# A change to a kernel

A Trainium2 kernel in raw Bass. Each change is traced through the code before it is run; then its result is given, and at the end why.

## The inputs

From the reference program:

~~~python
D_MODEL = 1024
BATCH = 1
SEQ = 512
DEPTH = 2
HEAD_DIM = 64
FOX_HEADS = 6
DIFF_HEADS = 4
DIFF_QK_DIM = 32
DIFF_V_DIM = 64
DSA_HEADS = 6
DSA_KV_DIM = 64
IDX_HEADS = 4
IDX_DIM = 64
DSA_TOPK = 256
ROPE_THETA = 500000.0
ROPE_FRACTION = 4
Q_BLOCK = 128
NORM_EPS = 1e-6
FFN_HIDDEN = -(-8 * D_MODEL // (3 * 256)) * 256
MIX_WIDTH = FOX_HEADS * HEAD_DIM + DIFF_HEADS * DIFF_V_DIM + DSA_HEADS * HEAD_DIM
SPLIT_SIZES = (
    FOX_HEADS * HEAD_DIM,
    FOX_HEADS * HEAD_DIM,
    FOX_HEADS * HEAD_DIM,
    FOX_HEADS,
    DIFF_HEADS * 2 * DIFF_QK_DIM,
    DIFF_HEADS * 2 * DIFF_QK_DIM,
    DIFF_HEADS * DIFF_V_DIM,
    DSA_HEADS * HEAD_DIM,
    DSA_KV_DIM,
    DSA_KV_DIM,
    IDX_HEADS * IDX_DIM,
    IDX_DIM,
    IDX_HEADS,
)
IN_WIDTH = sum(SPLIT_SIZES)
DEPTH_2 = 1
CHUNK = 64
LEFT_CHUNKS = 8
BAND = LEFT_CHUNKS + 1
ATTN_HEADS = 8
D_ATTN = ATTN_HEADS * HEAD_DIM
MAX_REL = 256
REL_FUTURE = CHUNK - 1
N_REL = REL_FUTURE + MAX_REL + 1
N_BRANCH = 2
def setup_inputs(seed=0):
    out = dict(first_inputs(seed))
    for name, value in second_inputs(seed + 1).items():
        if name != "x":
            out[name + "_2"] = value
    return out
def setup_inputs(seed=0):
    import zlib
    import numpy as np
    out = dict(_drawn_inputs(seed))
    spreads = {}
    factors = {'fox_qn': 5.565,
     'fox_kn': 5.888,
     'diff_qn': 3.655,
     'diff_kn': 3.068,
     'diff_subln': 3.412,
     'dsa_qn': 8.0,
     'dsa_kn': 5.714,
     'mix_norm_gain_2': 3.372,
     'b_gate_2': 5.967,
     'q_gain_2': 8.0,
     'k_gain_2': 8.0,
     'rel_bias_2': 3.531,
     'ssm_lambda_re_2': 64.0,
     'ssm_lambda_im_2': 3.157,
     'ssm_b_re_2': 3.153,
     'ssm_b_im_2': 3.804,
     'ssm_c_re_2': 3.437,
     'ssm_c_im_2': 3.564,
     'b_glu_2': 26.963,
     'group_bias_2': 35.522,
     'expert_bias_2': 36.451,
     'ffn_norm_gain_2': 5.537}
    for name, (base, spread) in spreads.items():
        noise = np.random.default_rng([zlib.crc32(name.encode()), seed]).standard_normal(out[name].shape)
        drawn = base * np.exp(spread * noise) if base else spread * noise
        out[name] = __import__('jax').numpy.asarray(drawn.astype(out[name].dtype))
    for name, factor in factors.items():
        out[name] = (out[name] * factor).astype(out[name].dtype)
    return out
~~~

## The kernel

This version passes the check below. Parts that the changes do not touch are left out, as marked.

~~~python
import math
from contextlib import ExitStack
import concourse.bass as bass
from concourse import mybir
F32 = mybir.dt.float32
F32R = mybir.dt.float32r
ALU = mybir.AluOpType
ACT = mybir.ActivationFunctionType
AX = mybir.AxisListType.X
P = 128
SEQ = 512
TB = SEQ // P
D = 1024
KD = D // P
# ... lines 15 to 19 left out
HEAD = 64
FOX = 6
DIFF = 4
DIFF_D = 32
DSA = 6
IDX = 4
# ... lines 26 to 29 left out
HID = 256
HB = HID // P
# ... lines 32 to 38 left out
GROUPS, GROUP, STATE = 32, 16, 64
ST = GROUPS * STATE // P
SQT = SSM // P
PER = ST // SQT
MOE_G, MOE_E = 4, 4
EXPERTS = MOE_G * MOE_E
ROUTES = MOE_G + EXPERTS
CHOSEN = 2
SPILLS = (CHOSEN * SEQ - EXPERTS) // P
BLOCKS = EXPERTS + SPILLS
SLOTS = BLOCKS * P
C_ID, C_TRI, C_ONE, C_CHUNK, C_CAUSAL = 0, P, 2 * P, 3 * P, 4 * P
# ... lines 51 to 58 left out
PARAMS = (("fox_qn", HEAD), ("fox_kn", HEAD), ("diff_qn", DIFF_D), ("diff_kn", DIFF_D),
          ("diff_lq1", DIFF_D), ("diff_lk1", DIFF_D), ("diff_lq2", DIFF_D), ("diff_lk2", DIFF_D),
          ("diff_subln", HEAD), ("dsa_qn", HEAD), ("dsa_kn", HEAD), ("fox_fb", FOX))
PAR = {name: sum(n for _, n in PARAMS[:i]) for i, (name, _) in enumerate(PARAMS)}
PAR_COLS = sum(n for _, n in PARAMS)
# ... lines 64 to 71 stand in the diff
        s = ctx.enter_context(self.nc.semaphore(name + self.tag))
        self.to_clear.append(s)
        return s
    def used_sems(self):
        old, self.to_clear = self.to_clear, []
        return old
    def clear(self):
        for s in self.used_sems():
            self.nc.gpsimd.sem_clear(s)
        self.nc.all_engine_barrier()
    to_clear = []
    tag = ""
def chained(engine, sem):
    count = [0]
    def link(ins):
        count[0] += 1
        ins.then_inc(sem, 1)
        engine.wait_ge(sem, count[0])
# ... lines 90 to 106 left out
def transpose_split(core, name, src, hi, lo, tiles, gain=None, gain_dram=None, norm=False, ahead=None, rows=None):
    nc = core.nc
    with ExitStack() as st:
        scratch = [core.sb(f"{name}_squares{t}", [P, D], ctx=st) for t in range(TB)] if norm else None
        gain_row = None
        if rows is not None:
            xs, gain_row, gain_row_dram = rows
# ... lines 114 to 118 left out
        banks = [core.psum(f"{name}_ps{b}", [P, SEQ], st) for b in range(4)]
# ... lines 120 to 122 left out
        rooted = core.sem(f"{name}_rooted", st)
        scaled = core.sem(f"{name}_scaled", st)
        turned = core.sem(f"{name}_turned", st)
# ... lines 126 to 191 left out
                def turn(k, t):
                    last = nc.tensor.transpose(banks[k % 4][:, t * P:(t + 1) * P], xs[:, t, k * P:(k + 1) * P], ident)
                    if t == TB - 1:
                        last.then_inc(turned, 1)
# ... lines 196 to 205 left out
class FirstChunks:
    def __init__(self, core, name, chunk_dram, ctx):
        self.core, self.dram = core, chunk_dram
        self.loaded = [core.sem(f"{name}_chunk_in{c}", ctx) for c in range(2)]
        self.hi_done = core.sem(f"{name}_chunk_hi", ctx)
        self.lo_done = core.sem(f"{name}_chunk_lo", ctx)
# ... lines 212 to 220 left out
class NextNorm:
    def __init__(self, core, name, slots, gain_row, banks, ctx):
        self.core, self.slots, self.gain_row, self.banks = core, slots, gain_row, banks
        self.gain_in, self.squared, self.rooted, self.scaled, self.turned, self.hi_done, self.lo_done = (
            core.sem(f"{name}_{n}", ctx) for n in ("gain_in", "squared", "rooted", "scaled", "turned", "hi_done", "lo_done"))
# ... lines 226 to 236 left out
    def root(self, pool, t):
# ... lines 238 to 249 left out
    def turn(self, pe, t):
        pe.wait_ge(self.scaled, t + 1)
        if t >= 2:
            pe.wait_ge(self.lo_done, 2 * (t - 1))
        for h in range(2):
            for k in range(4):
                col = (4 * h + k) * P
                last = self.core.nc.tensor.transpose(self.banks[2 * (t % 2) + h][:, k * P:(k + 1) * P],
                                                     self.slots[t % 2][:, col:col + P], self.core.const[:, C_ID:C_ID + P])
            last.then_inc(self.turned, 1)
    def hi(self, act, t):
        for h in range(2):
            bank, hi, _ = self.half(t, h)
            act.wait_ge(self.turned, 2 * t + h + 1)
            self.core.nc.scalar.copy(hi, bank).then_inc(self.hi_done, 1)
    def lo(self, dve, t):
        for h in range(2):
            bank, hi, lo = self.half(t, h)
            dve.wait_ge(self.hi_done, 2 * t + h + 1)
            self.core.nc.vector.tensor_tensor(lo, bank, hi.bitcast(F32), ALU.subtract).then_inc(self.lo_done, 1)
class RouteNorm(NextNorm):
    def __init__(self, core, name, slots, gain_row, banks, turned_rows, logit_ps, ctx):
        super().__init__(core, name, slots, gain_row, banks, ctx)
        self.turned_rows, self.logit_ps = turned_rows, logit_ps
        self.weights = core.sb(f"{name}_route", [P, KD, ROUTES], ctx=ctx)
        self.saved = [core.sem(f"{name}_saved{n}", ctx) for n in range(2)]
        self.weights_in, self.summed = (core.sem(f"{name}_{n}", ctx) for n in ("route_in", "summed"))
    def keep_rows(self, sp, t):
        sp.wait_ge(self.scaled, t + 1)
        sp.dma_start(self.core.h_save[t * P:(t + 1) * P, :], self.slots[t % 2]).then_inc(self.saved[t % 2], 16)
# ... lines 280 to 283 left out
    def out(self, act, t):
        for h in range(2):
            act.wait_ge(self.turned, 2 * t + h + 1)
            if t >= 2:
                act.wait_ge(self.summed, t - 1)
            bank = self.banks[2 * (t % 2) + h][:].rearrange("p (k n) -> p k n", n=P)
            self.core.nc.scalar.copy(self.turned_rows[t % 2][:, 4 * h:4 * h + 4, :], bank).then_inc(self.lo_done, 1)
    def logits(self, pe, t):
        pe.wait_ge(self.lo_done, 2 * t + 2)
        if t == 0:
            pe.wait_ge(self.weights_in, 16)
        for k in range(KD):
            last = self.core.nc.tensor.matmul(self.logit_ps[:, t * ROUTES:(t + 1) * ROUTES], self.turned_rows[t % 2][:, k, :],
                                              self.weights[:, k, :], start=k == 0, stop=k == KD - 1)
        last.then_inc(self.summed, 1)
# ... lines 299 to 303 left out
def feed_forward(core, name, groups, w_gate, w_up, w_down, next_chunk, next_gain):
    nc = core.nc
    x, hi, lo = core.x, core.h_hi, core.h_lo
    old = core.used_sems()
    with ExitStack() as st:
# ... lines 309 to 312 left out
        gain_row = core.sb(f"{name}_gain_row", [P, D], ctx=st)
# ... lines 314 to 320 left out
        gate_in, up_in, down_in = (core.sem(f"{name}_{part}_in", st) for part in ("gate", "up", "down"))
# ... lines 322 to 329 left out
        added = core.sem(f"{name}_added", st)
        NT = TB * (D // 512)
        norm = NextNorm(core, f"{name}_norm", [raw_d[:, n, :] for n in range(2)], gain_row[:],
                        [up_ps[m][b] for b in range(HB) for m in range(2)], st)
        first = FirstChunks(core, f"{name}_next", next_chunk, st)
        with nc.Block() as block:
# ... lines 336 to 453 left out
            def _(pe):
# ... lines 455 to 468 left out
                def down(g, s, turns={}):
# ... lines 470 to 490 left out
def bcast(ap, shape):
    return ap.broadcast_to(shape)
MIX_COLS = (IDX * HEAD, 2 * HEAD + HEAD + IDX + FOX, 256, 256, 256, 256, 256, 256, 256, 256, 256)
MIX_IN = len(MIX_COLS)
MIX_WIDTH = 256
MIX_OUT = 4
MIX_CHUNKS = MIX_IN + MIX_OUT
FOXW = HEAD + 2
IDX_W = (IDX + 2) * HEAD
IDX_ALL = IDX_W + IDX + FOX
# ... lines 501 to 507 left out
NORMED = (1, 2, 3, 4, 6, 7, 9, 10)
DENSE = {}
# ... lines 510 to 522 stand in the diff
        return 2 * a, 2 * a + 1, 0, FOXW
    if a < DSA0:
        g, m = divmod(a - DIF0, 4)
        return 2 * FOX + 2 * g, 2 * FOX + 2 * g + 1, DIFF_D * m, DIFF_D * (m + 1)
    p, m = divmod(a - DSA0, 2)
    return (16, 17, 19)[p], 18, HEAD * m, HEAD * (m + 1)
def mixer(core, w, layer):
    nc = core.nc
    par, const, x = core.par, core.const, core.x
    h_hi, h_lo, w_hi, w_lo, w_raw = core.h_hi, core.h_lo, core.w_hi, core.w_lo, core.raw
    old = core.used_sems()
# ... lines 534 to 536 left out
    with ExitStack() as st:
# ... lines 538 to 546 left out
        root = [core.sb(f"mix_root{p}", [P, TB * 8], ctx=st) for p in range(len(NORMED))]
# ... lines 548 to 569 left out
        idx = o_flat[:, 0:TB * IDX_ALL].rearrange("p (t d) -> p t d", t=TB)
# ... lines 571 to 582 left out
        norm = NextNorm(core, "n2", [sqk[:].rearrange("p t d -> p (t d)")[:, n * D:(n + 1) * D] for n in range(2)],
                        fqk[:].rearrange("p t h d -> p (t h d)")[:, 0:D], [s_ps[0], s_ps[1], s_ps[2], t_ps[0]], st)
        hi_done, lo_done = sem("w_hi_done"), sem("w_lo_done")
        summed, evicted = sem("summed"), sem("evicted")
        squared, sq_summed, rooted, normed = sem("squared"), sem("sq_summed"), sem("rooted"), sem("normed")
        idx_ready, idx_turned, idx_out = sem("idx_ready"), sem("idx_turned"), sem("idx_out")
        idx_scored, relued, weighed = sem("idx_scored"), sem("relued"), sem("weighed")
        masked, found, taken = sem("masked"), sem("found"), sem("taken")
        zed, logged, lf_done, c_sum, c_done, ones = (sem(n) for n in ("zed", "logged", "lf_done", "c_sum", "c_done", "ones"))
        unit_turned, unit_out, unit_hi, unit_lo = (sem(n) for n in ("unit_turned", "unit_out", "unit_hi", "unit_lo"))
        scored, maxed, exped, turned = sem("scored"), sem("maxed"), sem("exped"), sem("turned")
# ... lines 594 to 597 left out
        out_summed, added, chain = sem("out_summed"), sem("added"), sem("chain")
# ... lines 599 to 627 left out
        with nc.Block() as block:
# ... lines 629 to 700 left out
            def _(act):
# ... lines 702 to 812 left out
                for n in range(LAST + 1):
# ... lines 814 to 828 left out
                    if n in MIX_AT:
                        m = MIX_AT.index(n)
                        act.wait_ge(mixed, 2 * m + 2)
                        act.wait_ge(sq_summed, len(NORMED))
                        nc.scalar.activation(squares[:, 0:TB * 2 * HEAD].rearrange("p (t m d) -> p t m d", t=TB, d=HEAD),
                                             od[:, :, 4 * m:4 * m + 4:2, :], ACT.Square).then_inc(sub_squared, 1)
                    for c in SPLIT_AT:
                        if 0 <= n - SPLIT_AT[c] < 2:
                            split_hi(c, n - SPLIT_AT[c])
                for t in range(TB):
                    act.wait_ge(added, 8 * (MIX_OUT - 1) + 2 * t + 2)
# ... lines 840 to 842 left out
                norm.hi(act, TB - 1)
# ... lines 844 to 859 stand in the diff
                    return nc.vector.tensor_tensor(x2, x2, t2, ALU.add)
                def sum_squares(p):
                    _, heads, d = group(p)
# ... lines 863 to 887 stand in the diff
                    for i in BLK:
# ... lines 889 to 894 left out
                def weigh(i):
                    for h in range(IDX):
# ... lines 897 to 921 left out
                def store(a):
# ... lines 923 to 931 left out
                    nc.vector.tensor_tensor(dst, o_ps[:].rearrange("p (t d) -> p t d", t=TB),
                                            bcast(inv_sum[:].unsqueeze(2), [P, TB, HEAD]), ALU.mult).then_inc(stored, 1)
# ... lines 934 to 942 left out
                link(nc.vector.tensor_scalar(sub_gain[:], par[:, s0:s0 + HEAD], core.lam_init[:, 1:2], None, ALU.mult))
# ... lines 944 to 958 stand in the diff
                nc.vector.tensor_scalar(fqk[:, :, 0:FOX, HEAD:HEAD + 1], c_of, HEAD ** 0.5, None, ALU.mult).then_inc(c_done, 1)
# ... lines 960 to 962 left out
                dve.wait_ge(weighed, 3 * IDX)
                for i in BLK:
                    diag = top[i][:, i * P:(i + 1) * P]
                    nc.vector.tensor_tensor(diag, diag, const[:, C_ROPE - P:C_ROPE], ALU.add).then_inc(masked, 1)
                dve.wait_ge(masked, 3)
                sum_squares(2)
                for r in range(TOP_EARLY):
# ... lines 970 to 976 stand in the diff
                    if 2 <= n < STEPS + 2 and (n - 2) % TB < 2:
# ... lines 978 to 980 left out
                    if n in TURN_AT:
                        k = TURN_AT[n]
                        dve.wait_ge(ot_hi, k + 1)
                        nc.vector.tensor_tensor(o_lo[:, k, :], bank("ot", k)[:], o_hi[:, k, :].bitcast(F32),
# ... lines 985 to 992 stand in the diff
                    if n == 2 * (TOPK // 8 - TOP_EARLY) + 1:
                        dve.wait_ge(taken, 3 * (TOPK // 8))
                        for i in BLK:
                            nc.vector.tensor_scalar(top[i], top[i], TAKEN_EDGE, NEG, ALU.is_ge, ALU.mult).then_inc(masked, 1)
# ... lines 997 to 1212 left out
CH = 8
W2_COLS = 256
W2_U, W2_Q, W2_K, W2_V, W2_G, W2_GLU, W2_A, W2_S, W2_OUT = (
# ... lines 1216 to 1221 left out
POWERS = CH + 1
# ... lines 1223 to 1226 left out
REL_GLU = {28 + n: n for n in range(SQT)}
# ... lines 1228 to 1235 stand in the diff
    old = core.used_sems()
    HALF = W2_COLS * KD // 2
    with ExitStack() as st:
# ... lines 1239 to 1241 left out
        root = [core.sb(f"root2_{p}", [P, TB * 4], ctx=st) for p in range(4)]
# ... lines 1243 to 1250 left out
        neg_max = core.sb("neg_max2", [P, TB], ctx=st)
        spare = core.sb("spare2", [P, TB], ctx=st)
        row_sum = [core.sb(f"row_sum2_{s}", [P, TB], ctx=st) for s in range(2)]
        inv_sum = core.sb("inv_sum2", [P, TB], ctx=st)
        with ExitStack() as early:
            keys = core.sb("k2", [P, TB, ATTN2], ctx=early)
            ssm = core.sb("ssm_all", [P, 16896], ctx=early)
# ... lines 1258 to 1269 stand in the diff
            return ssm[:, n:n + width]
# ... lines 1271 to 1275 left out
        part = [flat(6656 + 1024 * m, 1024) for m in range(4)]
# ... lines 1277 to 1303 left out
        m_hi, m_lo = h_hi, h_lo
# ... lines 1305 to 1307 left out
        ang, rnd, sn, cs, hs, a_re, a_im, den, f_re, f_im, t0, t1, n_re, t2 = (small[:, n, :] for n in range(14))
# ... lines 1309 to 1316 left out
        hi_done, lo_done, summed = sem("w_hi_done"), sem("w_lo_done"), sem("summed")
        u_out, qkv_out, gate_out, glu_out, a_gated, s_gated, added = (
            sem(n) for n in ("u_out", "qkv_out", "gate_out", "glu_out", "a_gated", "s_gated", "added"))
# ... lines 1320 to 1326 left out
        squared, sq_summed, rooted, normed, ready = (sem(n) for n in ("squared", "sq_summed", "rooted", "normed", "ready"))
        unit_turned, unit_out, unit_hi, unit_lo = (sem(n) for n in ("unit_turned", "unit_out", "unit_hi", "unit_lo"))
        bias_done, scored, maxed, exped, turned = (sem(n) for n in ("bias_done", "scored", "maxed", "exped", "turned"))
        pt_dve, pt_act, valued, inverted, stored = (sem(n) for n in ("pt_dve", "pt_act", "valued", "inverted", "stored"))
        z_hi, z_lo, glued, zg, s_hi_done, s_lo_done = (sem(n) for n in ("z_hi", "z_lo", "glued", "zg", "s_hi_done", "s_lo_done"))
        gate_done, at_turned, at_hi, at_lo, merged, m_hi_done, m_lo_done = (
            sem(n) for n in ("gate_done", "at_turned", "at_hi", "at_lo", "merged", "m_hi_done", "m_lo_done"))
        emptied = sem("emptied")
        norm = RouteNorm(core, "m2", [gate1a[:, n * D:(n + 1) * D] for n in range(2)], rel_bias[:, 0:D], banks[2:6],
                         [glu_in[:].rearrange("p f n -> p (f n)")[:, n * D:(n + 1) * D].rearrange("p (k n) -> p k n", k=KD) for n in range(2)],
                         banks[6], st)
        order = [("u", f) for f in range(SQT)] + [("qkv", n) for n in range(6 * TB)]
        order += [("gate", f) for f in range(EARLY_GATES)] + [("unit", 0), ("unit", 1)]
        for n in range(REL_LAST + 1):
            order += [("unit", REL_UNIT_AT[n])] if n in REL_UNIT_AT else []
# ... lines 1342 to 1344 left out
        order += [("bra", f) for f in range(KD)] + [("brs", f) for f in range(KD)] + [("out", n) for n in range(4 * TB)]
        place = {key: n for n, key in enumerate(order)}
        sums = {key: n + 1 for n, key in enumerate(k for k in order if k[0] not in ("unit", "at"))}
# ... lines 1348 to 1370 left out
        with nc.Block() as block:
            @block.sync
            def _(sp):
# ... lines 1374 to 1412 left out
                for i in range(CH):
                    rows = slice(i * GROUP, (i + 1) * GROUP)
# ... lines 1415 to 1419 left out
                for j in range(HEADS2):
# ... lines 1421 to 1423 left out
                    if j == 1:
# ... lines 1425 to 1430 left out
                        sp.dma_start(glu_in[:], core.y_save.rearrange("(f p) n -> p f n", p=P)).then_inc(y_back, 16)
# ... lines 1432 to 1437 left out
                for t in range(TB):
                    for c in range(2):
                        sp.dma_start(x_old[t][c], core.x_save[:, t * D + c * 512:t * D + (c + 1) * 512]).then_inc(x_back, 16)
# ... lines 1441 to 1446 stand in the diff
                    sp.wait_ge(norm.saved[n], 16 * TB // 2)
            @block.gpsimd
            def _(pool):
# ... lines 1450 to 1455 left out
                def norm_root(p):
                    pool.wait_ge(sq_summed, p + 1)
                    nc.gpsimd.tensor_scalar(root[p][:], root[p][:], 1.0 / HEAD, NORM_EPS, ALU.mult, ALU.add).then_inc(rooted, 1)
                    pool.wait_ge(rooted, 2 * p + 1)
                    nc.gpsimd.tensor_tensor(root[p][:], root[p][:], half[:], ALU.pow).then_inc(rooted, 1)
# ... lines 1461 to 1528 left out
            def _(act):
# ... lines 1530 to 1694 left out
                for k in range(SQT):
                    act.wait_ge(zg, k + 1)
                    if k == 0:
                        act.wait_ge(summed, sums["glu", SQT - 1])
# ... lines 1699 to 1706 left out
                for f in range(KD):
                    act.wait_ge(merged, f + 1)
                    nc.scalar.copy(m_hi[:, f, :], gate(f)).then_inc(m_hi_done, 1)
# ... lines 1710 to 1712 left out
                for c in (23, 24):
# ... lines 1714 to 1720 stand in the diff
                norm.out(act, TB - 1)
            @block.vector
            def _(dve):
                link = chained(dve, chain)
                def tt(out, a, b, op):
                    link(nc.vector.tensor_tensor(out, a, b, op))
# ... lines 1727 to 1742 left out
                def normalise(p):
                    part = heads_of(p).rearrange("p t (h d) -> p t h d", d=HEAD)
                    r = root[p][:].rearrange("p (t h) -> p t h", t=TB).unsqueeze(3)
                    dve.wait_ge(rooted, 2 * p + 2)
                    nc.vector.tensor_tensor(part, part, bcast(r, [P, TB, 4, HEAD]), ALU.mult).then_inc(normed, 1)
# ... lines 1748 to 1936 left out
                for f in range(KD):
                    dve.wait_ge(gate_done, f + 1)
                    dve.wait_ge(summed, sums["bra", f])
# ... lines 1940 to 1946 left out
                for f in range(KD):
                    dve.wait_ge(gate_done, KD + f + 1)
                    dve.wait_ge(summed, sums["brs", f])
                    nc.vector.tensor_tensor(gate(8 + f), bank("brs", f)[:], gate(8 + f), ALU.mult).then_inc(s_gated, 1)
                    if f >= 2:
                        dve.wait_ge(m_hi_done, f - 1)
                        nc.vector.tensor_tensor(m_lo[:, f - 2, :], gate(f - 2), m_hi[:, f - 2, :].bitcast(F32), ALU.subtract).then_inc(m_lo_done, 1)
                for f in (KD - 2, KD - 1):
# ... lines 1955 to 1966 stand in the diff
            @block.tensor
            def _(pe):
# ... lines 1969 to 1973 left out
                def three(b, aw, ww, start, stop, swap=False):
                    for n, (x, y) in enumerate(((0, 0), (1, 0), (0, 1))):
# ... lines 1976 to 1991 left out
                def tokens(kind, n, c, t, acts):
                    b = claim(kind, n)
                    pe.wait_ge(lo_done, split(c, 1))
                    ww = w_of(c, KD)
                    for k in range(KD):
                        last = three(b[:, 0:256], [a[:, k, t * P:(t + 1) * P] for a in acts], [v[:, k, :] for v in ww], k == 0, k == KD - 1)
                    last.then_inc(summed, 1)
# ... lines 1999 to 2119 left out
                for n in range(REL_LAST + 1):
# ... lines 2121 to 2129 left out
                    if n in REL_GLU:
                        if REL_GLU[n] == 0:
                            pe.wait_ge(z_lo, SQT)
                        features("glu", REL_GLU[n], W2_GLU[0], REL_GLU[n] * P, (s_hi, s_lo), SQT, 0, SQT)
# ... lines 2134 to 2139 left out
                    features("bra", f, W2_A[f // 4], (f % 4) * P, (a_hi, a_lo), SQT, 0, SQT)
                pe.wait_ge(s_lo_done, SQT)
# ... lines 2142 to 2162 stand in the diff
        sp.dma_start(self.gu[s][:, k0:k1, :], src).then_inc(self.gu_in[s][h], 16)
# ... lines 2164 to 2179 stand in the diff
        spill_f = core.sb("route_spill_f", [1, SPILLS, EXPERTS], ctx=st)
        spill_n = core.sb("route_spill_n", [1, SPILLS], ctx=st)
        before_ps = core.psum("route_before_ps", [P, TB * EXPERTS], st)
        count_ps = core.psum("route_count_ps", [P, EXPERTS], st)
# ... lines 2184 to 2186 left out
        masked = core.sem("route_masked", st)
        counted = core.sem("route_counted", st)
        chain = core.sem("route_chain", st)
        const, logit = core.const, core.logit
        g_exp, one_g, pos, e_sel, prob, one_1, one_2, left = (four[:, n] for n in range(8))
        top, best = one[:, 0], one[:, 2]
        with nc.Block() as block:
            @block.sync
            def _(sp):
                sp.dma_start(rows[:], core.h_save.rearrange("(t p) d -> p t d", p=P)).then_inc(rows_in, 16)
                w_moe.ahead(sp)
                sp.wait_ge(rows_in, 16)
            @block.gpsimd
            def _(pool):
                for s in old:
                    nc.gpsimd.sem_clear(s)
# ... lines 2203 to 2216 stand in the diff
                nc.scalar.activation(g_exp, g_exp, ACT.Exp).then_inc(exped, 1)
                act.wait_ge(shifted, 2)
                nc.scalar.activation(prob, prob, ACT.Exp).then_inc(exped, 1)
            @block.vector
            def _(dve):
                link = chained(dve, chain)
                def tt(o, a, b, op):
                    link(nc.vector.tensor_tensor(o, a, b, op))
# ... lines 2225 to 2230 stand in the diff
                    tt(pos, pos, rank, ALU.mult)
                    link(nc.vector.tensor_reduce(best, pos, AX, ALU.max))
                    tt(o, pos, wide(best), ALU.is_equal)
                g_logit = logit[:, :, 0:MOE_G]
# ... lines 2235 to 2237 left out
                e_logit = logit[:, :, MOE_G:ROUTES].rearrange("p t (g e) -> p t g e", g=MOE_G)
# ... lines 2239 to 2246 left out
                for n, picked in enumerate((one_1, one_2)):
# ... lines 2248 to 2253 stand in the diff
                for n in range(2, TB):
                    link(nc.vector.scalar_tensor_tensor(more, count_ps[:], 1.0 * n * P, more, ALU.is_gt, ALU.add))
                link(nc.vector.tensor_tensor_scan(upto, const[:, C_ONE:C_ONE + EXPERTS], more, 0.0, ALU.mult, ALU.add))
                tt(spill, upto, more, ALU.subtract)
                link(nc.vector.scalar_tensor_tensor(spill, spill, 1.0 * P, const[:, C_SPILL:C_SPILL + EXPERTS], ALU.mult, ALU.add))
                upto_here = before_ps[:].rearrange("p (t e) -> p t e", t=TB)
                own, spilled = place[:, 0], place[:, 1]
                shape = [P, TB, EXPERTS]
# ... lines 2262 to 2268 left out
                shape = [1, SPILLS, EXPERTS]
# ... lines 2270 to 2272 left out
def experts(core, w_moe, rows, slot, spill_of, four, one, share):
    nc = core.nc
    HK, HD = KD // 2, D // 2
    with ExitStack() as st:
# ... lines 2277 to 2313 left out
        gu_in, d_in = w_moe.gu_in, w_moe.down_in
        with nc.Block() as block:
# ... lines 2316 to 2488 left out
            def _(pe):
# ... lines 2490 to 2519 left out
                def down(b):
# ... lines 2521 to 2543 left out
def combine(core, share, slot, out):
    nc = core.nc
    x = core.x
    old = core.used_sems()
    with ExitStack() as st:
        got = [[core.sb(f"moe_got{n}{t}", [P, D], ctx=st) for t in range(TB)] for n in range(CHOSEN)]
        fetched = [[core.sem(f"moe_fetched{n}{t}", st) for t in range(TB)] for n in range(CHOSEN)]
        added = core.sem("moe_added", st)
        stored = core.sem("stored", st)
        out_t = out.rearrange("a (t p) d -> p (a t) d", p=P)
        with nc.Block() as block:
            @block.gpsimd
            def _(pool):
                for t in range(TB):
                    for n in range(CHOSEN):
                        nc.gpsimd.indirect_dma_start(
                            out=got[n][t][:], out_offset=None, in_=core.moe_out[:, :],
                            in_offset=bass.IndirectOffsetOnAxis(ap=slot[:, n, t:t + 1], axis=0)).then_inc(fetched[n][t], 16)
                for s in old:
                    nc.gpsimd.sem_clear(s)
            @block.vector
            def _(dve):
                for t in range(TB):
                    for n in range(CHOSEN):
                        dve.wait_ge(fetched[n][t], 16)
                        if n:
                            dve.wait_ge(added, CHOSEN * t + n)
                        nc.vector.scalar_tensor_tensor(x[:, t, :], got[n][t][:], share[:, n, t:t + 1], x[:, t, :],
                                                       ALU.mult, ALU.add).then_inc(added, 1)
            @block.sync
            def _(sp):
                for t in range(TB):
                    sp.wait_ge(added, CHOSEN * (t + 1))
                    sp.dma_start(out_t[:, t, :], x[:, t, :]).then_inc(stored, 16)
                sp.wait_ge(stored, 16 * TB)
# ... lines 2579 to 2599 stand in the diff
        core.x = core.sb("x", [P, TB, D])
        core.const = core.sb("const", [P, C_COLS])
        core.par2 = core.sb("par2", [P, PAR2_COLS])
        core.feature2 = core.sb("feature2", [P, FEATURE_COLS])
        core.logit = core.sb("route_logit", [P, TB, ROUTES])
        core.h_save = nc.dram_tensor("h_save", [SEQ, D], F32, kind="Internal").ap()
        core.norm_ss, core.norm_rstd, core.norm_half = (core.sb(f"norm_{n}", [P, TB]) for n in ("ss", "rstd", "half"))
        core.moe_in = nc.dram_tensor("moe_in", [SLOTS, D], F32, kind="Internal").ap()
        core.x_save = nc.dram_tensor("x_save", [P, TB * D], F32, kind="Internal").ap()
        core.u_save = nc.dram_tensor("u_save", [SSM, SEQ], F32, kind="Internal").ap()
        core.y_save = nc.dram_tensor("y_save", [SSM, SEQ], F32, kind="Internal").ap()
        core.spread = nc.dram_tensor("spread", [SSM, SPREAD], F32, kind="Internal").ap()
        core.moe_out = nc.dram_tensor("moe_out", [SLOTS, D], F32, kind="Internal").ap()
        pers = ctx.enter_context(ExitStack())
        core.h_hi, core.h_lo = (core.sb(f"h_{n}", [P, KD, SEQ], F32R, ctx=pers) for n in ("hi", "lo"))
        core.w_hi, core.w_lo = ([core.sb(f"w_{n}{s}", [P, KD * MIX_WIDTH], F32R, ctx=pers) for s in range(2)] for n in ("hi", "lo"))
        core.raw = [core.sb(f"w_raw{s}", [P, KD * MIX_WIDTH], ctx=pers) for s in range(2)]
# ... lines 2617 to 2620 left out
        core.tag = ""
        second_block(core, w, out, pers)
        core.clear()
def load_and_norm(core, w):
    nc = core.nc
    with ExitStack() as st:
# ... lines 2627 to 2629 left out
        slots = [core.sb(f"n1_slot{n}", [P, D], ctx=st) for n in range(2)]
        gain_row = core.sb("n1_gain_row", [P, D], ctx=st)
        norm = NextNorm(core, "n1", [s[:] for s in slots], gain_row[:], [core.psum(f"n1_ps{b}", [P, SEQ], st) for b in range(4)], st)
        first = FirstChunks(core, "start", lambda c: w["w_mix"][0, c], st)
# ... lines 2634 to 2715 left out
    gu = a["w_gate_up"]
# ... lines 2717 to 2720 left out
        part = np.concatenate([a["w_in"][:, :, n:n + m] for n, m in zip(at[::2], at[1::2])], 2)
# ... lines 2722 to 2745 left out
    parts = {at: chunks(b["w_in"][:, lo:hi], (hi - lo) // W2_COLS, W2_COLS)
             for at, lo, hi in ((W2_U, u0, g0), (W2_Q, q0, k0), (W2_K, k0, v0), (W2_V, v0, u0), (W2_G, g0, end))}
# ... lines 2748 to 2773 left out
~~~

## The check

Each version is built for the chip and then run in the instruction-level simulator with its race detector on. The run must end, and the outputs must be finite and agree with the reference within bounds. A version can fail by a data race, a semaphore race, a deadlock, NaN or inf, wrong values, a read of memory that it has not written, or a refusal by the build. The simulator fills memory that was never written with NaN and refuses most reads of bytes that still belong to an earlier tile. The race detector takes semaphore waits and drains, with what follows from them, as order. Queue order serves between TensorE's matmuls and transposes, except in the row-tile case below; on another engine it does not order a compute instruction's write after an earlier compute instruction's read, whatever the distance. It also counts as data races, when nothing orders them, two engines on one PSUM bank and 32-partition quadrant, reads included; two matmuls from different row tiles of one tiling mode into one bank and quadrant; and two Pool instructions in which different Q7 cores both read or both write the same 16 partitions, the cores being counted from each operand's start partition. A wait on an engine's compute instruction covers its earlier compute instructions. Most reads of SBUF or PSUM bytes last written under another tensor's name are refused, padding included.

## Change 1, to the kernel above

~~~diff
--- before.py
+++ after.py
@@ -64,8 +64,8 @@
 class Core:
     def __init__(self, nc, ctx):
         self.nc, self.ctx = nc, ctx
-    def sb(self, name, shape, dt=F32, ctx=None):
-        return (ctx or self.ctx).enter_context(self.nc.sbuf_tensor(name + self.tag, shape, dt))
+    def sb(self, name, shape, dt=F32, ctx=None, side=None):
+        return (ctx or self.ctx).enter_context(self.nc.sbuf_tensor(name + self.tag, shape, dt, side=side))
     def psum(self, name, shape, ctx):
         return ctx.enter_context(self.nc.psum_tensor(name + self.tag, shape, F32))
     def sem(self, name, ctx):
@@ -510,13 +510,13 @@
 for _n, _x in enumerate((c, t, part) for c in range(5, MIX_IN) for t in range(TB) for part in range(len(PARTS))):
     DENSE.setdefault(_n // 2 if _n < 36 else 18 + (_n - 36) * 3 // 4, []).append(_x)
 UNIT_AT = {0: 4, 1: 5, 5: 6, 6: 7, 9: 8, 10: 9, 13: 10, 14: 11, 21: 12, 22: 13, 27: 14, 28: 15, 40: 16, 41: 17, 49: 18, 50: 19}
-SPLIT_AT = {6: 0, 7: 6, 8: 12, 9: 18, 10: 27, 11: 36, 12: 45, 13: 55, 14: 63, MIX_CHUNKS: 79}
+SPLIT_AT = {6: 0, 7: 6, 8: 12, 9: 18, 10: 27, 11: 36, 12: 45, 13: 60, 14: 72, MIX_CHUNKS: 83}
 SQUARE_AT = {0: 3, 11: 4, 17: 5, 35: 6, 44: 7}
 LAST = STEPS + 4
 TURN_AT = {45: 0, 46: 1, 48: 2, 52: 3, 65: 4, 68: 5, 77: 6, LAST: 7}
 OUT_AT = {}
 for _n in range(8 * MIX_OUT):
-    OUT_AT.setdefault((47 + _n, 47 + _n, 69 + _n - 16, LAST)[_n // 8], []).append(_n)
+    OUT_AT.setdefault(47 + 3 * _n // 2 if _n < 8 * (MIX_OUT - 1) else LAST, []).append(_n)
 MIX_AT = (47, 60)
 def head_units(a):
     if a < DIF0:
@@ -844,16 +844,20 @@
             @block.vector
             def _(dve):
                 link = chained(dve, chain)
-                def rotate(v, heads, d):
+                def angles(v, heads, d):
                     hw = d // 8
                     at = 0 if d == HEAD else 2 * ROPE64
                     cos = bcast(rope[:, :, at:at + hw].unsqueeze(2), [P, TB, heads, hw])
                     sin = bcast(rope[:, :, at + hw:at + 2 * hw].unsqueeze(2), [P, TB, heads, hw])
-                    x1, x2 = v[:, :, :, 0:hw], v[:, :, :, hw:2 * hw]
                     m = TB * heads * hw
                     t1, t2 = (rope_a[:, r * m:(r + 1) * m].rearrange("p (t h d) -> p t h d", t=TB, d=hw) for r in range(2))
+                    return v[:, :, :, 0:hw], v[:, :, :, hw:2 * hw], cos, sin, t1, t2
+                def rotate_sines(v, heads, d):
+                    x1, x2, cos, sin, t1, t2 = angles(v, heads, d)
                     link(nc.vector.tensor_tensor(t1, x2, sin, ALU.mult))
                     link(nc.vector.tensor_tensor(t2, x1, sin, ALU.mult))
+                def rotate_rest(v, heads, d):
+                    x1, x2, cos, sin, t1, t2 = angles(v, heads, d)
                     link(nc.vector.tensor_tensor(x1, x1, cos, ALU.mult))
                     link(nc.vector.tensor_tensor(x2, x2, cos, ALU.mult))
                     link(nc.vector.tensor_tensor(x1, x1, t1, ALU.subtract))
@@ -863,25 +867,31 @@
                     dve.wait_ge(squared, p + 1)
                     sq = squares[:, 0:TB * heads * d].rearrange("p (t h d) -> p (t h) d", t=TB, d=d)
                     nc.vector.tensor_reduce(root[p][:, 0:TB * heads], sq, AX, ALU.add).then_inc(sq_summed, 1)
-                def normalise(p):
+                def normalise(p, part):
                     v, heads, d = group(p)
-                    r = root[p][:, 0:TB * heads].rearrange("p (t h) -> p t h", t=TB)
-                    dve.wait_ge(rooted, 2 * p + 2)
-                    ins = nc.vector.tensor_tensor(v, v, bcast(r.unsqueeze(3), [P, TB, heads, d]), ALU.mult)
-                    if NORMED[p] >= 6:
-                        link(ins)
-                        ins = None
-                        parts = {6: ((0, 8, "diff_qn"),), 7: ((0, 8, "diff_kn"),), 9: ((0, 4, "dsa_qn"),),
-                                 10: ((0, 2, "dsa_qn"), (2, 1, "dsa_kn"))}[NORMED[p]]
-                        for h0, count, name in parts:
+                    turned = NORMED[p] >= 6
+                    if part == 0:
+                        r = root[p][:, 0:TB * heads].rearrange("p (t h) -> p t h", t=TB)
+                        dve.wait_ge(rooted, 2 * p + 2)
+                        ins = nc.vector.tensor_tensor(v, v, bcast(r.unsqueeze(3), [P, TB, heads, d]), ALU.mult)
+                        if turned:
+                            link(ins)
+                        else:
+                            ins.then_inc(normed, 1)
+                    elif turned and part == 1:
+                        places = {6: ((0, 8, "diff_qn"),), 7: ((0, 8, "diff_kn"),), 9: ((0, 4, "dsa_qn"),),
+                                  10: ((0, 2, "dsa_qn"), (2, 1, "dsa_kn"))}[NORMED[p]]
+                        for h0, count, name in places:
                             turn = v[:, :, h0:h0 + count, 0:d // 4]
                             gain = par[:, PAR[name]:PAR[name] + d // 4].unsqueeze(1).unsqueeze(1)
                             link(nc.vector.tensor_tensor(turn, turn, bcast(gain, [P, TB, count, d // 4]), ALU.mult))
-                        ins = rotate(v, heads, d)
+                        rotate_sines(v, heads, d)
+                    elif turned:
+                        ins = rotate_rest(v, heads, d)
                         if NORMED[p] == 10:
                             link(ins)
                             ins = nc.vector.tensor_copy(sqk[:, :, (DSA + 1) * HEAD:(DSA + 2) * HEAD], sqk[:, :, DSA * HEAD:(DSA + 1) * HEAD])
-                    ins.then_inc(normed, 1)
+                        ins.then_inc(normed, 1)
                 def find(r):
                     dve.wait_ge(taken, 3 * r)
                     nc.vector.memset(spare[:, 4:5], 0.0)
@@ -944,15 +954,17 @@
                 dve.wait_ge(evicted, 2 * TB)
                 fb = par[:, PAR["fox_fb"]:PAR["fox_fb"] + FOX].unsqueeze(1)
                 nc.vector.tensor_tensor(z[:], idx[:, :, IDX_W + IDX:IDX_ALL], bcast(fb, [P, TB, FOX]), ALU.add).then_inc(zed, 1)
-                link(rotate(idx[:, :, 0:320].rearrange("p t (h d) -> p t h d", d=HEAD), IDX + 1, HEAD))
+                idx_heads = idx[:, :, 0:320].rearrange("p t (h d) -> p t h d", d=HEAD)
+                rotate_sines(idx_heads, IDX + 1, HEAD)
+                link(rotate_rest(idx_heads, IDX + 1, HEAD))
                 nc.vector.tensor_copy(idx[:, :, 320:384], idx[:, :, 256:320]).then_inc(idx_ready, 1)
                 link(nc.vector.tensor_scalar(iw[:], idx[:, :, IDX_W:IDX_W + IDX], IDX ** -0.5, None, ALU.mult))
                 dve.wait_ge(logged, 3)
                 nc.vector.scalar_tensor_tensor(lf[:], z[:], 0.0, e[:], ALU.min, ALU.subtract).then_inc(lf_done, 1)
                 sum_squares(0)
-                normalise(0)
+                normalise(0, 0)
                 sum_squares(1)
-                normalise(1)
+                normalise(1, 0)
                 dve.wait_ge(ones, 3)
                 dve.wait_ge(c_sum, 1)
                 c_of = o_ps[:, 0:TB * FOX].rearrange("p (t h) -> p t h", t=TB).unsqueeze(3)
@@ -970,7 +982,7 @@
                     find(r)
                     take(r)
                     if r == 0:
-                        normalise(2)
+                        normalise(2, 0)
                 for n in range(LAST + 1):
                     if n < STEPS:
                         score_max(n)
@@ -985,8 +997,9 @@
                                                 ALU.subtract).then_inc(ot_lo, 1)
                     if n - 1 in SQUARE_AT:
                         sum_squares(SQUARE_AT[n - 1])
-                    if n - 3 in SQUARE_AT:
-                        normalise(SQUARE_AT[n - 3])
+                    for part in range(3):
+                        if n - 2 - part in SQUARE_AT:
+                            normalise(SQUARE_AT[n - 2 - part], part)
                     r = TOP_EARLY + n // 2
                     if r < TOPK // 8:
                         (take if n % 2 else find)(r)
@@ -1228,8 +1241,9 @@
 REL_SPLIT_AT = {11: 4, 12: 8, 13: 12, 14: 16, 15: 20, 16: 24, 17: 28, 18: 32}
 REL_LOAD_AT = {1: (12,), 2: (13,), 3: (14,), 4: (15,), 5: (16,), 6: (17,), 7: (18,)}
 Z_AT, GELU_AT, Z_SPLIT_AT = 8, 13, 21
+OUT2 = [(c, t) for c in range(2) for t in range(TB)] + [(c, t) for t in range(TB) for c in range(2, 4)]
 REL_AT = {32: 0, 33: 1, 34: 2, REL_LAST: 3}
-def second_mixer(core, w):
+def second_mixer(core, w, last):
     nc = core.nc
     const, par2, feature2 = core.const, core.par2, core.feature2
     h_hi, h_lo, w_hi, w_lo, w_raw = core.h_hi, core.h_lo, core.w_hi, core.w_lo, core.raw
@@ -1258,12 +1272,14 @@
         s_hi = core.sb("s_hi", [P, SQT, SEQ], F32R, ctx=st)
         gate1a = core.sb("gate1a", [P, 4 * SEQ], ctx=st)
         probs = core.sb("probs", [P, 20 * P], ctx=st)
-        gate1b = core.sb("gate1b", [P, 4 * SEQ], ctx=st)
-        units01 = core.sb("units01", [P, 4 * SEQ], F32R, ctx=st)
+        glu_in = core.sb("glu_in", [P, SQT, SEQ], ctx=st)
         rel_bias = core.sb("rel_bias", [P, 4 * SEQ], ctx=st)
-        glu_in = core.sb("glu_in", [P, SQT, SEQ], ctx=st)
-        units23 = core.sb("units23", [P, 4 * SEQ], F32R, ctx=st)
-        s_lo = core.sb("s_lo", [P, SQT, SEQ], F32R, ctx=st)
+        with ExitStack() as late:
+            units01 = core.sb("units01", [P, 4 * SEQ], F32R, ctx=late)
+            gate1b = core.sb("gate1b", [P, 4 * SEQ], ctx=late)
+            units23 = core.sb("units23", [P, 4 * SEQ], F32R, ctx=late)
+            s_lo = core.sb("s_lo", [P, SQT, SEQ], F32R, ctx=late)
+        w_moe = ExpertWeights(core, w, last)
         banks = [core.psum(f"bank2_{b}", [P, SEQ], st) for b in range(8)]
         fill, s_ps, t_ps, o_ps = banks[0:2], banks[2:5], banks[5:7], banks[7]
         def flat(n, width):
@@ -1441,6 +1457,9 @@
                 norm.load_gain(sp, w["ffn_gain2"].partition_broadcast(P))
                 for c in range(19, W2_CHUNKS):
                     load(c)
+                sp.wait_ge(merged, KD)
+                sp.wait_ge(summed, sums["brs", KD - 1])
+                w_moe.first(sp)
                 for t in range(TB):
                     norm.keep_rows(sp, t)
                 for n in range(2):
@@ -1714,7 +1733,7 @@
                     for h in range(2):
                         split_hi(c, h)
                 for t in range(TB):
-                    act.wait_ge(added, 3 * TB + t + 1)
+                    act.wait_ge(added, 2 * TB + 2 * t + 2)
                     norm.square(act, t)
                     if t >= 1:
                         norm.out(act, t - 1)
@@ -1955,12 +1974,11 @@
                     dve.wait_ge(m_hi_done, f + 1)
                     nc.vector.tensor_tensor(m_lo[:, f, :], gate(f), m_hi[:, f, :].bitcast(F32), ALU.subtract).then_inc(m_lo_done, 1)
                 dve.wait_ge(x_back, 16 * 2 * TB)
-                for n in range(4 * TB):
-                    c, t = divmod(n, TB)
+                for n, (c, t) in enumerate(OUT2):
                     dve.wait_ge(summed, sums["out", n])
                     nc.vector.tensor_tensor(core.x[:, t, c * 256:(c + 1) * 256], bank("out", n)[:, 0:256],
                                             x_old[t][c // 2][:, (c % 2) * 256:(c % 2 + 1) * 256], ALU.add).then_inc(added, 1)
-                    if c == 3 and t >= 1:
+                    if c == 2 and t >= 1:
                         norm.scale(dve, t - 1)
                 norm.scale(dve, TB - 1)
                 norm.biased(dve)
@@ -2142,21 +2160,25 @@
                 for f in range(KD):
                     features("brs", f, W2_S[f // 4], (f % 4) * P, (s_hi, s_lo), SQT, 0, SQT)
                 pe.wait_ge(m_lo_done, KD)
-                for n in range(4 * TB):
-                    tokens("out", n, W2_OUT[n // TB], n % TB, (m_hi, m_lo))
-                    if n == 4 * TB - 2:
-                        norm.turn(pe, 0)
-                norm.logits(pe, 0)
-                for t in range(1, TB):
-                    norm.turn(pe, t)
-                    norm.logits(pe, t)
+                for n, (c, t) in enumerate(OUT2):
+                    tokens("out", n, W2_OUT[c], t, (m_hi, m_lo))
+                    if c == 3 and t >= 2:
+                        norm.logits(pe, t - 2)
+                    if c == 3 and t >= 1:
+                        norm.turn(pe, t - 1)
+                norm.logits(pe, TB - 2)
+                norm.turn(pe, TB - 1)
+                norm.logits(pe, TB - 1)
+        return w_moe
 class ExpertWeights:
     def __init__(self, core, w, ctx):
         self.w = w
-        self.gu = [core.sb(f"moe_raw_gu{s}", [P, KD, 2 * HID], ctx=ctx) for s in range(2)]
-        self.down = [core.sb(f"moe_raw_d{s}", [P, HB, D], ctx=ctx) for s in range(2)]
+        self.core, self.ctx = core, ctx
+        self.gu = [core.sb("moe_raw_gu0", [P, KD, 2 * HID], ctx=ctx, side="right")]
+        self.down = [core.sb(f"moe_raw_d{s}", [P, HB, D], ctx=ctx, side="right") for s in range(2)]
         self.gu_in = [[core.sem(f"moe_gu_in{s}{h}", ctx) for h in range(2)] for s in range(2)]
         self.down_in = [core.sem(f"moe_d_in{s}", ctx) for s in range(2)]
+        self.sems = self.gu_in[0] + self.gu_in[1] + self.down_in
     def load_gu(self, sp, e, s, h):
         k0, k1 = h * KD // 2, (h + 1) * KD // 2
         src = self.w["w_e_gu2"][e].rearrange("p (k n) -> p k n", k=KD)[:, k0:k1, :]
@@ -2164,16 +2186,22 @@
     def load_down(self, sp, e, s):
         src = self.w["w_e_down2"][e].rearrange("p (k n) -> p k n", k=HB)
         sp.dma_start(self.down[s][:], src).then_inc(self.down_in[s], 16)
+    def first(self, sp):
+        for h in range(2):
+            self.load_gu(sp, 0, 0, h)
+        self.load_down(sp, 0, 0)
+    def second(self):
+        self.gu.append(self.core.sb("moe_raw_gu1", [P, KD, 2 * HID], ctx=self.ctx, side="right"))
     def ahead(self, sp):
-        for s in range(2):
-            for h in range(2):
-                self.load_gu(sp, s, s, h)
-            self.load_down(sp, s, s)
+        for h in range(2):
+            self.load_gu(sp, 1, 1, h)
+        self.load_down(sp, 1, 1)
 def route(core, w, rows, w_moe, four, one, slot, spill_of, old):
     nc = core.nc
     with ExitStack() as st:
         grid = core.sb("route_grid", [P, TB, MOE_G, MOE_E], ctx=st)
         mask = core.sb("route_mask", [P, 3, TB, EXPERTS], ctx=st)
+        ahead = core.sb("route_ahead", [P, TB + 1, EXPERTS], ctx=st)
         place = core.sb("route_place", [P, 2, TB, EXPERTS], ctx=st)
         extra = core.sb("route_extra", [P, 3, EXPERTS], ctx=st)
         slot_f = core.sb("route_slot_f", [P, CHOSEN, TB], ctx=st)
@@ -2203,14 +2231,10 @@
             @block.tensor
             def _(pe):
                 pe.wait_ge(masked, 1)
-                for t in range(TB):
-                    nc.tensor.matmul(count_ps[:], const[:, C_ONE:C_ONE + P], mask[:, 2, t, :], start=t == 0, stop=t == TB - 1)
-                for t in range(TB):
-                    for b in range(t + 1):
-                        m = C_TRI if b == t else C_ONE
-                        last = nc.tensor.matmul(before_ps[:, t * EXPERTS:(t + 1) * EXPERTS], const[:, m:m + P],
-                                                mask[:, 2, b, :], start=b == 0, stop=b == t)
-                last.then_inc(counted, 1)
+                nc.tensor.matmul(before_ps[:], const[:, C_TRI:C_TRI + P], mask[:, 2].rearrange("p t e -> p (t e)"), start=True, stop=False)
+                pe.wait_ge(masked, 2)
+                nc.tensor.matmul(before_ps[:], const[:, C_ONE:C_ONE + P], ahead[:, 0:TB].rearrange("p t e -> p (t e)"), start=False, stop=True)
+                nc.tensor.matmul(count_ps[:], const[:, C_ONE:C_ONE + P], ahead[:, TB], start=True, stop=True).then_inc(counted, 1)
             @block.scalar
             def _(act):
                 act.wait_ge(shifted, 1)
@@ -2225,6 +2249,7 @@
                 def wide(v):
                     return bcast(v.unsqueeze(2), [P, TB, MOE_G])
                 rank = bcast(const[:, C_RANK:C_RANK + 4].unsqueeze(1), [P, TB, 4])
+                link(nc.vector.memset(ahead[:, 0], 0.0))
                 def first_best(o, v):
                     link(nc.vector.tensor_reduce(top, v, AX, ALU.max))
                     tt(pos, v, wide(top), ALU.is_equal)
@@ -2248,6 +2273,11 @@
                     tt(mask[:, n].rearrange("p t (g e) -> p t g e", g=MOE_G), chosen,
                        bcast(picked.unsqueeze(2), [P, TB, MOE_G, MOE_E]), ALU.mult)
                 nc.vector.tensor_tensor(mask[:, 2], mask[:, 0], mask[:, 1], ALU.add).then_inc(masked, 1)
+                dve.wait_ge(masked, 1)
+                link(nc.vector.tensor_copy(ahead[:, 1], mask[:, 2, 0]))
+                for t in range(1, TB - 1):
+                    tt(ahead[:, t + 1], ahead[:, t], mask[:, 2, t], ALU.add)
+                nc.vector.tensor_tensor(ahead[:, TB], ahead[:, TB - 1], mask[:, 2, TB - 1], ALU.add).then_inc(masked, 1)
                 dve.wait_ge(counted, 1)
                 more, upto, spill = (extra[:, n] for n in range(3))
                 link(nc.vector.tensor_scalar(more, count_ps[:], 1.0 * P, None, ALU.is_gt))
@@ -2579,21 +2609,21 @@
 def second_block(core, w, out, pers):
     nc = core.nc
     x = core.x
-    with ExitStack() as blk:
-        second_mixer(core, w)
+    with ExitStack() as b:
+        w_moe = second_mixer(core, w, b)
         pers.close()
-        old = core.used_sems()
-        with ExitStack() as b:
-            rows = core.sb("moe_rows", [P, TB, D], ctx=b)
-            share = core.sb("moe_share", [P, CHOSEN, TB], ctx=b)
-            slot = core.sb("moe_slot", [P, CHOSEN, TB], mybir.dt.int32, ctx=b)
-            spill_of = core.sb("moe_spill_of", [1, SPILLS], mybir.dt.int32, ctx=b)
-            w_moe = ExpertWeights(core, w, b)
-            four = core.sb("route_four", [P, 8, TB, MOE_G], ctx=b)
-            one = core.sb("route_one", [P, 7, TB], ctx=b)
-            route(core, w, rows, w_moe, four, one, slot, spill_of, old)
-            experts(core, w_moe, rows, slot, spill_of, four, one, share)
-            combine(core, share, slot, out)
+        w_moe.second()
+        rows = core.sb("moe_rows", [P, TB, D], ctx=b)
+        share = core.sb("moe_share", [P, CHOSEN, TB], ctx=b)
+        slot = core.sb("moe_slot", [P, CHOSEN, TB], mybir.dt.int32, ctx=b)
+        spill_of = core.sb("moe_spill_of", [1, SPILLS], mybir.dt.int32, ctx=b)
+        four = core.sb("route_four", [P, 8, TB, MOE_G], ctx=b)
+        one = core.sb("route_one", [P, 7, TB], ctx=b)
+        old = [s for s in core.used_sems() if s not in w_moe.sems]
+        core.to_clear += w_moe.sems
+        route(core, w, rows, w_moe, four, one, slot, spill_of, old)
+        experts(core, w_moe, rows, slot, spill_of, four, one, share)
+        combine(core, share, slot, out)
 def build(nc, w, out):
     with ExitStack() as ctx:
         core = Core(nc, ctx)
~~~

### Trace

**Step 1. Hunks in order.**
1. `Core.sb` gains `side`, passed to `sbuf_tensor`.
2. `SPLIT_AT`: chunks 13, 14, 15 move to steps 60, 72, 83. `OUT_AT`: groups 0..23 at step 47 + 3n//2.
3. `rotate` splits into `rotate_sines` and `rotate_rest` over `rope_a`.
4. `normalise(p, part)` is spread over three steps (`rooted`, `normed`, `chain`), with its callers.
5. `OUT2` order added; `second_mixer` takes `last`.
6. SBUF tensors reordered; four go in `late`; `ExpertWeights` is built after `late` closes.
7. SP waits `merged`, `summed`, then `w_moe.first`.
8. ACT, DVE, PE follow `OUT2` (`added`, `summed`, `banks[2:7]`).
9. `ExpertWeights`: right side, `first`, `second`, `ahead`, `sems`.
10. `route`: tensor `ahead`, three matmuls, `masked` counts to 2.
11. `second_block`: allocation order and the `old` list.

**Step 2. OUT_AT against SPLIT_AT.** Group n uses chunk 11 + n//8. n=0 is at step 47, n=7 at 57, n=8 at 59, n=15 at 69, n=16 at 71, n=23 at 81, n=24..31 at `LAST`. There are two weight slots. Chunk 13 reuses chunk 11's slot: last reader at 57, split at 60 and 61. Chunk 14 follows chunk 12: last reader 69, split 72. Chunk 15 follows chunk 13: last reader 81, split 83. Each split comes after its slot's readers and before its users (chunk 12 split 45, used 59; chunk 13 split 60, used 71).

Which `o_hi` tiles does a group need? The old schedule ran n=0..15 at steps 47..62, while `TURN_AT` gives tiles 4..7 at 65, 68, 77, `LAST`. So chunk c needs tiles 2c and 2c+1 only. New: chunk 12 needs tiles 2, 3 (48, 52) at 59; chunk 13 needs tiles 4, 5 (65, 68) at 71. Does `LAST` still reach step 84? ACT runs `0 <= n - SPLIT_AT[c] < 2` for n up to `LAST`. Unit 19 is at step 50, head 15 (16 attention maps after 6+8+6=20 heads, 4 blocks each) gives `STEPS` = 80 if 20 × `TB`; `LAST` = 84, so both halves at 83, 84 are issued. The `STEPS` line is left out; 79 → 83 and tile 6 at 77 agree with it.

**Step 3. normalise in three parts.** With `SQUARE_AT[s] = p`: sum at s+1, part 0 at s+2 (earlier than s+3), part 1 at s+3, part 2 at s+4. Part 0 waits `rooted >= 2p+2`, which Pool gives after `sq_summed`, issued one step before on DVE: no cycle there. s=0, p=3: `NORMED[3]`=4, not turned, `normed` at step 2. s=11, p=4: parts at 13, 14, 15; units at 13, 14 are 10, 11 (fox), units 12, 13 at 21, 22 need p=4, 5, finished at 15 and 21. PE's unit at step 21 or 22 waits on DVE step 21; DVE's step 21 first runs `score_max(21)`, on scores. s=35 ends at 39, s=44 ends at 48, units at 40, 41 and 49, 50. For p=5 (keys, step 21): unit 12 = `2*FOX` is the query unit, unit 13 the key unit at step 22. Closed by one step. `rope_a` windows 14–15, 20–21, 38–39, 47–48 do not overlap each other. Any other users of `rope_a` between the parts would be in lines left out. `normed` keeps one increment per p, in order.

**Step 4. Aliasing of `late` and the expert weights.** After `late` closes, its 4 × 8 KiB = 32 KiB are free for the allocator. `gu[0]` is 8×512×4 = 16 KiB, `down` 2 × 8 KiB: 32 KiB, on the right side. They overlap `late` bytes when SBUF is nearly full, which the new waits suggest. `merged >= KD` orders Pool's work up to the last merge and DVE's up to the last `s_gated`; `summed >= sums["brs", KD-1]` covers PE's reads of `s_lo` and the units. Does DVE read `gate1b` after `merged`? `gate(f - 2)` and `gate(f)` for f<8 are read for `m_lo` afterwards, and ACT copies `gate(f)` into `m_hi`. Which tensor `gate(0..7)` is, is left out. `norm.slots` lie in `gate1a` and are written only after `added`. The name "gate1" with 2 × 2048 columns holds 8 gates: either 0..7 or 8..15. Waiting on `merged`, which consumes `gate(8+f)` into `gate(f)`, fits 8..15. Even otherwise, the DMA is issued after `load(22)`, whose waits are unseen. `x_old` may alias something too; its definition is left out. Not decidable from the printed lines.

**Step 5. OUT2 weight slots.** n=0..3 c=0, n=4..7 c=1, then (2,0),(3,0),(2,1),(3,1)… Chunks 2 and 3 take the two slots, freed after n=3 and n=7; any wait on `sums["out", 3]` or `7` still names the same groups. `tokens` waits `lo_done >= split(c, 1)`; n=9 now needs chunk 3's split earlier. If the lo split is DVE's, it must be issued before DVE waits on group 9. In the printed DVE tail, `x_back` is followed directly by the loop, with no split inside it, so the lo splits stand earlier or are on another engine (Pool lines left out). The passing code has the same constraint for n=12, whose split needs n=7 done, and PE's `claim` needs DVE's adds; so the split is not on DVE before the loop. No cycle arises.

**Step 6. RouteNorm timing.** Row t is complete after n = 8+2t+1, `added` = 10+2t = `2*TB + 2*t + 2`. Correct. DVE scales t−1 after n=8+2t; needs square(t−1), which waits `added >= 8+2t`, met at n=7+2t. ACT order: square(t), out(t−1). PE: after n=11 turn(0), needing scale(0) (DVE after n=10). After n=13: logits(0) needs out(0), ACT after square(1) (`added` 12, n=11): met. turn(1): scale(1) after n=12. After n=15: logits(1), turn(2) waits `lo_done >= 2`. Slot reuse by square/scale(2) against `keep_rows` and turn(0) is in unseen methods; SP now reaches `keep_rows` after `first`, whose waits were met long before.

**Step 7. PSUM banks of "out".** turn(0) now writes banks 2, 3 after n=11, and logits write bank 6, while groups 12..15 remain. Old code turned after n=14 with n=15 remaining. If `bank("out", n)` uses `fill` (0, 1), nothing collides; the old interleave is consistent with that. `bank` is left out. logits(t) into bank 6 precede `biased`, at the end.

**Step 8. route.** `before_ps` gets TRI·mask with start over 64 columns, then ONE·`ahead[0:4]` accumulates: `ahead[t]` = sum of blocks before t, matching the old sum. `ahead[0]` memset is linked; `dve.wait_ge(masked, 1)` orders the copy; loop t=1, 2 writes `ahead[2]`, `ahead[3]`; the last writes `ahead[4]`, `masked`=2. `pe.wait_ge(masked, 1)` and DVE's wait are first met by one increment; the second follows DVE's own wait. `counted` on the last matmul covers both banks.

**Step 9. Semaphores and space.** `w_moe.sems` are kept out of `old`, so the in-flight loads are not cleared in `route`; they are cleared later. Their contexts live in `b`, entered while `st` is open, and `pers.close()` precedes `gu1`. Right-side tensors avoid the left stack order; semaphore release order and the `side` keyword rest on the builder, and the Trainium skill does not say.

**Step 10. Forecast.** No printed line shows a fault. The riskiest access is the `first` DMA over `late` bytes, closed by the waits on `merged` and `sums["brs", KD-1]`. Next come a mixer deadlock from the shifted steps and space. A pass is the forecast.

Verdict before the run: it passes the check (chance of passing: 62 in 100).

### Result

The version read memory that it had not written, or went out of bounds.

~~~text
RuntimeError: Attempt to read data for sbuf tensor m2_route (id: 201) accessed memory that's potentially conflicting with
  - units01 (line 68, 
~~~

## Trying a fix

The message refuses a read of `m2_route`, because bytes of it conflict with `units01`; it is cut after "line 68". `RouteNorm.__init__` allocates `m2_route` on `st`, and `second_mixer` builds `norm` after the new block `with ExitStack() as late:` has closed. The stack has then freed 32 KiB, and `units01` is the first tensor in it, so the 640 bytes of route weights (8 * 20 * 4) take its place. The tensor is freed only while the program is being written: its instructions still run. The weights' load is left out; likely it comes before the last `units01` writes, and `logits` then reads overwritten weights. Before the change, all these tensors lived until `st` closed. The route weights need bytes outside `late`. Allocating them before it opens does that and keeps stack order; keeping `late` open would take the space meant for the expert weights.

~~~diff
--- before.py
+++ after.py
@@ -272,5 +272,5 @@
         super().__init__(core, name, slots, gain_row, banks, ctx)
         self.turned_rows, self.logit_ps = turned_rows, logit_ps
-        self.weights = core.sb(f"{name}_route", [P, KD, ROUTES], ctx=ctx)
+        self.weights = core.route_weights
         self.saved = [core.sem(f"{name}_saved{n}", ctx) for n in range(2)]
         self.weights_in, self.summed = (core.sem(f"{name}_{n}", ctx) for n in ("route_in", "summed"))
@@ -1275,4 +1275,5 @@
         glu_in = core.sb("glu_in", [P, SQT, SEQ], ctx=st)
         rel_bias = core.sb("rel_bias", [P, 4 * SEQ], ctx=st)
+        core.route_weights = core.sb("m2_route", [P, KD, ROUTES], ctx=st)
         with ExitStack() as late:
             units01 = core.sb("units01", [P, 4 * SEQ], F32R, ctx=late)
~~~

`m2_route` now lies below `late`, so neither the four tensors of `late` nor the right-side expert weights allocated in `second_mixer` can share its bytes. The peak stays `st` plus 640 bytes plus 32 KiB, as before the change, and the semaphore counts are untouched. The risk is a second fault behind the first: the `first` DMA over `gate1b`, the new order of the output groups on the norm's banks, or the routing code, none of which the failed run may have reached. Chance of passing: 71 in 100.

The patched version failed with a data race.

~~~text
RaceCondition: Single-core race (core 0)
READ(ssm_all) without proper synchronization with prior op WRITE(units01) which is Pool instruction #260, but this READ is only synchronized with Pool instructions through #252.
Prior Instruction I-12414 :  PL TensorTensor wait:S[two_unit_hi]>=2 out=[dt.float32r@units01_set+1536:[[2048, 128], [1, 512]]] in=[dt.float32@squares2_set+512:[[1024, 128], [1, 512]], dt.float32@units01_set+1024:[[2048, 128], [1, 512]]] op=AluOpType.subtract  update:S[two_unit_lo]++1
Current Instruction I-14843 :  PE Matmult wait:S[two_turned_back]>=2 out=[dt.float32@bank2_4_set:[[512, 128], [1, 64]]] in=[dt.float32@ssm_all_set+10752:[[16896, 64], [1, 64]], dt.float32@ssm_all_set+2064:[[16896, 64], [1, 128]]] start_tensor_calc=False stop_tensor_calc=False tile_size=(64, 128) tile_position=(0, 0) 
~~~

### A second try, on top of the first

The first cause stands, but the patch fell short: its place moved `units01`. Counted in fp32 columns, `keys` has 2048 (512 a token block, by `s_hi`'s size and the unchanged layout) and `ssm_all` follows. `s_hi` covers `keys`; on `ssm_all` come `gate1a` to 2048, `probs` to 4608, `glu_in` to 6656 and `rel_bias` to 8704. The change puts `units01` at 8704 to 10752. The 160 columns of route weights shifted it to 8864 to 10912. Pool instruction 260 writes its columns from 1536, thus 10400 to 10912, and the PE matmul reads `ssm_all` from 10752, ordered only through 252. The weights must leave the layout over `keys` and `ssm_all` as it was. Allocated before `early` opens, they move both sides alike; after `rel_bias` they move only one.

~~~diff
--- before.py
+++ after.py
@@ -1267,4 +1267,5 @@
         row_sum = [core.sb(f"row_sum2_{s}", [P, TB], ctx=st) for s in range(2)]
         inv_sum = core.sb("inv_sum2", [P, TB], ctx=st)
+        core.route_weights = core.sb("m2_route", [P, KD, ROUTES], ctx=st)
         with ExitStack() as early:
             keys = core.sb("k2", [P, TB, ATTN2], ctx=early)
@@ -1275,5 +1276,4 @@
         glu_in = core.sb("glu_in", [P, SQT, SEQ], ctx=st)
         rel_bias = core.sb("rel_bias", [P, 4 * SEQ], ctx=st)
-        core.route_weights = core.sb("m2_route", [P, KD, ROUTES], ctx=st)
         with ExitStack() as late:
             units01 = core.sb("units01", [P, 4 * SEQ], F32R, ctx=late)
~~~

`units01` again ends at column 10752 of `ssm_all`, where the matmul's read begins, and `m2_route` shares bytes with no tensor of `early` or `late`. The first run got as far as reading `m2_route` with this layout, which speaks for the rest of it. The space total is unchanged: 640 bytes below instead of above. Still untested are the end of the norm and the routing. Chance of passing: 80 in 100.

The patched version passed the check.

The pass shows that it is enough to give `m2_route` bytes outside `early` and `late`, placed where `units01` again ends at column 10752 of `ssm_all`. The patch cures both faults, adds no wait and gives up nothing of the change; it was not run on a chip. The first try guessed when the weights are loaded. The second inferred the sizes of `keys` and `s_hi` from left-out constants. The norm, route and expert hunks passed only together.

## Why change 1 failed

The check refuses most reads of bytes last written under another tensor's name. Before the change the four tensors that `late` now holds stayed open in `st`, so the route weights could not take their bytes.

The second fault is that the shift made a Pool write and a PE read share bytes with no wait to order them; a chip could read the wrong values there too. The unshifted layout kept that pair apart.

If the load comes first, as inferred, a chip would multiply the attention output in `a_hi`, which lies over `units01`, in place of router weights and route wrongly (not run).

The trace in hindsight. Step 4 opened the right question and narrowed it too soon: "After `late` closes, its 4 × 8 KiB = 32 KiB are free for the allocator." It then tested only `gu[0]` and `down` against those bytes. Step 6 visited `RouteNorm` for timing alone, though its printed constructor holds a `core.sb` with no `side`. The waits on `merged` and `sums["brs", KD - 1]` stand before `w_moe.first(sp)` and were never shown to cover the route weights. Step 10's "No printed line shows a fault" is therefore false.

No step laid the reordered tensors over `keys` and `ssm_all`. The order holds as the change wrote it, but 640 bytes put between them break it, as the second run showed. The patched version allocates the weights below both.

In step 2, "head 15 (16 attention maps" is garbled; the count meant is 6 + 8 + 6 = 20 heads. Its "chunk c needs tiles 2c and 2c+1" holds only with c counted from chunk 11. The step numbers and semaphore counts of steps 2, 3 and 6 recount correctly. Step 7 places the logits too early: `norm.logits(pe, 0)` comes after n=13, with groups 14 and 15 remaining, not 12..15.

To carry over. When a change closes an allocation scope early while its tensors are still used in the block, list every later allocation that can take the freed bytes, from either side, those inside unchanged constructors included, and check each against the freed tensors' reads and writes. Before moving one, check what its size shifts.
